# A change to a kernel

A Trainium2 kernel in Tile. Each change is traced through the code before it is run; then its result is given, and at the end why.

## The inputs

From the reference program:

~~~python
D_MODEL = 1024
BATCH = 1
SEQ = 512
DEPTH = 1
GRID_W = 64
CTX_LEN = 256
EPS = 1e-6
GLA_HEADS = 4
GLA_DK = D_MODEL // 2 // GLA_HEADS
GLA_DV = D_MODEL // GLA_HEADS
GLA_QK = GLA_HEADS * GLA_DK
GLA_V = GLA_HEADS * GLA_DV
GLA_RANK = 16
GLA_TAU = 16.0
GLA_CHUNK = 64
SSM_INNER = 2 * D_MODEL
SSM_HEADDIM = 64
SSM_HEADS = SSM_INNER // SSM_HEADDIM
SSM_GROUPS = 4
SSM_HPG = SSM_HEADS // SSM_GROUPS
SSM_STATE = 128
SSM_BC = SSM_GROUPS * SSM_STATE
SSM_CONV = 4
CONV_LEFT = 2
SSM_CONV_DIM = SSM_INNER + 2 * SSM_BC
SSM_CHUNK = 128
D_FF = ((8 * D_MODEL // 3 + 255) // 256) * 256
IN_WIDTHS = (GLA_QK, GLA_QK, GLA_V, GLA_V, GLA_RANK, GLA_RANK,
             SSM_INNER, SSM_INNER, SSM_BC, SSM_BC, SSM_HEADS, SSM_HEADS,
             D_MODEL, D_MODEL)
D_IN = sum(IN_WIDTHS)
_first_inputs = first_inputs
_narrow_inputs = first_inputs
DEPTH_2 = 2
HEAD_DIM = 64
A_GROUPS = 4
A_WIDTH = A_GROUPS * HEAD_DIM
A_CHUNK = 128
B_HEADS = 4
B_WIDTH = B_HEADS * HEAD_DIM
def setup_inputs(seed=0):
    out = dict(first_inputs(seed))
    for name, value in second_inputs(seed + 1).items():
        if name != "x":
            out[name + "_2"] = value
    return out
def setup_inputs(seed=0):
    import zlib
    import numpy as np
    out = dict(_drawn_inputs(seed))
    spreads = {}
    factors = {}
    for name, (base, spread) in spreads.items():
        noise = np.random.default_rng([zlib.crc32(name.encode()), seed]).standard_normal(out[name].shape)
        drawn = base * np.exp(spread * noise) if base else spread * noise
        out[name] = __import__('jax').numpy.asarray(drawn.astype(out[name].dtype))
    for name, factor in factors.items():
        out[name] = (out[name] * factor).astype(out[name].dtype)
    return out
~~~

## The kernel

This version passes the check below. Parts that the changes do not touch are left out, as marked.

~~~python
from contextlib import ExitStack, nullcontext
import numpy as np
import concourse.bass as bass
import concourse.tile as tile
from concourse import mybir
F32 = mybir.dt.float32
F32R = mybir.dt.float32r
BF = mybir.dt.bfloat16
I32 = mybir.dt.int32
AF = mybir.ActivationFunctionType
OP = mybir.AluOpType
PSUM = bass.MemoryType.PSUM
DRAM = bass.MemoryType.DRAM
P = 128
D = 1024
S = 512
CTX = 256
NK = D // P
FF = 2816
NF = FF // P
EPS = 1e-6
LN_EPS = 1e-5
ALPHA = 4.0 ** 0.25
_WIDTHS = [512, 512, 1024, 1024, 16, 16, 2048, 2048, 512, 512, 32, 32, 1024, 1024]
_NAMES = ["q", "k", "v", "r", "lrf", "lrb", "z", "xs", "bm", "cm", "dtf", "dtb", "ga", "gb"]
def _feat(w, nc=1):
    K, C = w.shape
    n = 128 * nc
    return np.ascontiguousarray(w.reshape(K // P, P, C // n, n).transpose(2, 1, 0, 3).reshape(C // n, P, K // P * n))
def _tok(w, kk, n):
    K, C = w.shape
    return np.ascontiguousarray(
        w.reshape(K // (P * kk), kk, P, C // n, n).transpose(3, 0, 2, 1, 4).reshape(C // n, K // (P * kk), P, kk * n))
def _col(v):
    return np.asarray(v).reshape(-1, P).T
def _pad(a, rows):
    a = np.asarray(a)
    return np.concatenate([a, np.zeros((rows - a.shape[0],) + a.shape[1:], a.dtype)], 0)
class _Pack:
    def __init__(self):
        self.at, self.parts, self.n = {}, [], 0
    def add(self, name, a):
        a = np.ascontiguousarray(a, dtype=np.float32)
        assert a.shape[0] == P and a.ndim == 2, (name, a.shape)
        self.at[name] = (self.n, a.shape[1])
        self.parts.append(a)
        self.n += a.shape[1]
def prep(x):
    A = {}
# ... lines 50 to 55 left out
    def cols(n, a=0, b=None):
        o, w = at[n]
        return w_in[:, o + a:o + (w if b is None else b)]
# ... lines 59 to 175 left out
    def __init__(self, *t):
        self.t = t
    def __getitem__(self, i):
        return self.t[i // 2][:, (i % 2) * 256:(i % 2) * 256 + 256]
def build(tc, I, out, at, dbg=None, stop=None):
    nc = tc.nc
    V, SC, G, PE = nc.vector, nc.scalar, nc.gpsimd, nc.tensor
    M_, A_, S_ = OP.mult, OP.add, OP.subtract
    es = ExitStack()
    cp = es.enter_context(tc.tile_pool(name="cp", bufs=1))
    wp = es.enter_context(tc.tile_pool(name="wp", bufs=3))
    dp = es.enter_context(tc.tile_pool(name="dp", bufs=1, space=DRAM))
    cnt = [0]
    pools = []
    def nm(s):
        cnt[0] += 1
        return f"{s}_{cnt[0]}"
    class phase:
        def __init__(self, name):
            self.name = name
        def __enter__(self):
            self.es = ExitStack()
            pools.append(self.es.enter_context(tc.tile_pool(name=self.name, bufs=1)))
            return pools[-1]
        def __exit__(self, *a):
            pools.pop()
            return self.es.__exit__(*a)
    pending, last, recent = {}, {}, [None]
    nosync = mybir.DependencyInfo(mybir.DependencyClass.NoSync, mybir.DependencyReason.DATA)
    def new(pool, shape, dt, tag, bufs):
        t = pool.tile(shape, dt, tag=tag, bufs=bufs, name=nm(tag))
        pending[t.tensor.name] = (id(pool), tag)
        return t
    def note(o, ins):
        key = pending.pop(o.tensor.name, None)
        if key is not None:
            if key in last:
                tc.add_manual_dep(ins.ins, last[key].name, nosync, reason="slot order")
            last[key] = ins.ins
        recent[0] = ins.ins.name
        return ins
    def T(shape, tag, bufs=1, dt=F32, pool=None):
        return new(pool or pools[-1], shape, dt, tag, bufs)
    def W(tag, bufs=1, n=512, pool=None):
        return T([P, n], tag, bufs, F32, pool)
    banks = []
    class psum:
        def __init__(self, **tags):
            self.tags = tags
            assert sum(tags.values()) <= 8
        def __enter__(self):
            self.es = ExitStack()
            self.pool = self.es.enter_context(tc.tile_pool(name=nm("ps"), bufs=1, space=PSUM))
            banks.append(self)
        def __exit__(self, *a):
            banks.pop()
            return self.es.__exit__(*a)
    def PS(tag="sm"):
        return new(banks[-1].pool, [P, 512], F32, tag, banks[-1].tags[tag])
    def act(o, i, f, bias=0.0, scale=1.0, acc=None):
        ins = SC.activation(o, i, f, bias=bias, scale=scale, **({"accum_out": acc} if acc is not None else {}))
        note(o, ins)
        if acc is not None:
            note(acc, ins)
    def copy(o, i, scale=1.0):
        note(o, SC.activation(o, i, AF.Copy, scale=scale))
    def tt(o, a, b, op, e=V):
        note(o, e.tensor_tensor(o, a, b, op=op))
    def ts(o, a, s1, s2, op0, op1=None, e=V):
        if op1 is None:
            note(o, e.tensor_scalar(o, a, s1, None, op0=op0))
        else:
            note(o, e.tensor_scalar(o, a, s1, s2, op0=op0, op1=op1))
    def stt(o, a, s, b, op0, op1, e=V):
        note(o, e.scalar_tensor_tensor(o, a, s, b, op0=op0, op1=op1))
    def mm(o, l, r, st, sp):
        return note(o, PE.matmul(o, l, r, start=st, stop=sp))
    def load(o, i):
        return note(o, nc.sync.dma_start(o, i))
    def memset(o, v):
        return note(o, V.memset(o, v))
    def recip(o, i):
        note(o, V.reciprocal(o, i))
    def scan(o, d0, d1):
        note(o, V.tensor_tensor_scan(o, d0, d1, 0.0, op0=M_, op1=A_))
    C = cp.tile([P, I["cols"].shape[1]], F32, name="C")
    load(C, I["cols"])
    KC = cp.tile([P, I["consts"].shape[1]], F32, name="KC")
    def col(n, a=0, b=None):
        o, w = at[1][n]
        return C[:, o + a:o + (w if b is None else b)]
    def con(n):
        o, w = at[3][n]
        return KC[:, o:o + w]
    ones_b = cp.tile([P, 2], BF, name="ones_b")
    memset(ones_b, 1.0)
    mhalf = cp.tile([P, 1], F32, name="mhalf")
    memset(mhalf, -0.5)
    def rsq(a):
        tt(a, a, mhalf.to_broadcast(list(a.shape)), OP.pow, e=G)
    ident = con("ident")
    def tr(o, i):
        p = i.shape[0]
        note(o, PE.transpose(o, i, ident[:p, :p]))
    def wload(src, n=1024):
        raw = new(wp, [P, n], F32, "wr", 3)
        i = load(raw, src)
        if late[0]:
            tc.add_manual_dep(i.ins, late[0], nosync, reason="not before")
        return raw
    late = [None]
    spare = [False]
    def feed(src, n=1024, soon=True, gate=None, e=V):
        with tc.high_priority() if soon else nullcontext():
# ... lines 290 to 295 left out
            if spare[0]:
                ts(hi, raw, 1.0, None, M_)
                tt(lo, raw, hi.bitcast(F32), S_, e=G)
            else:
                copy(hi, raw)
                tt(lo, raw, hi.bitcast(F32), S_, e=e)
        return hi, lo
    def split(src, hl):
        copy(hl[0], src)
        tt(hl[1], src, hl[0].bitcast(F32), S_)
    PACE = (3, 3, 3, 3, 5, 4, 4, 1)
    pace = []
    def mm3(o, L, R, st, sp):
        first = mm(o, L[0], R[0], st, False)
        if pace:
            tc.add_manual_dep(first.ins, pace.pop(0), nosync, reason="pace")
        mm(o, L[0], R[1], False, False)
        mm(o, L[1], R[0], False, sp)
    def tap(n, a):
        if dbg is not None and n in dbg:
            load(dbg[n], a)
    def c4(a, nch=4):
        return a.rearrange("p (c t) -> p c t", c=nch)
    def row_rs(rows, e=EPS):
        n = len(rows)
        ss = T([P, 8], "ss8", 2)
        for t in range(n):
            for j in range(2):
                sq = W("sq")
                act(sq, rows[t][j], AF.Square, acc=ss[:, 2 * t + j:2 * t + j + 1])
        rs = T([P, 4], "rs4", 2)
        v = ss.rearrange("p (t j) -> p t j", j=2)
        tt(rs[:, :n], v[:, :n, 0], v[:, :n, 1], A_)
        ts(rs[:, :n], rs[:, :n], 1.0 / D, e, M_, A_)
        rsq(rs[:, :n])
        return rs
    def row_T(rows, k):
        p = PS()
        for t in range(len(rows)):
            tr(p[:, t * P:(t + 1) * P], rows[t][k // 4][:, (k % 4) * P:(k % 4) * P + P])
        return p
    qp = es.enter_context(tc.tile_pool(name="qp", bufs=1))
    def cond_col(src, bias, cc, k0, plus, tag):
        r = qp.tile([P, NK], F32, name=tag)
        sums = []
        prev = recent[0]
        def late(i):
            tc.add_manual_dep(i.ins, prev, nosync, reason="not before")
        for j in range(2):
            acc = W("cacc", NC[0])
            late(memset(acc, 0.0))
            load(acc[0:1], bias[:, k0 + 512 * j:k0 + 512 * j + 512])
            for k in range(NK):
                w = W("cw", NC[1])
# ... lines 350 to 353 left out
            for i in range(2):
                copy(s2[:, i], acc)
                tt(s3 if i else acc, acc, s2[:, i], S_, e=G)
            sums.append([s2[:, 0], s2[:, 1], s3])
        yield None
# ... lines 359 to 365 left out
    def silu_cols(src, tag):
        c1, th = qp.tile([P, NK], F32, name=tag), qp.tile([P, NK], F32, name=tag + "t")
        act(th, src, AF.Tanh, scale=0.5)
        stt(th, th, 1.0, src, A_, M_)
        ts(c1, th, 0.5, None, M_)
        return [c1[:, k:k + 1] for k in range(NK)]
    def to_row(c, scale, name):
        t = qp.tile([P, NK], F32, name=name)
        ts(t, c, scale, None, M_)
        d = dp.tile([NK, P], F32, name=name + "d")
        load(d.rearrange("k p -> p k"), t)
        return d.rearrange("k p -> (k p)")[None, :].to_broadcast([P, D])
    def row(d, tag, bufs=1):
        r = W(tag, bufs, 1024)
        load(r, d)
        return r
    Cl = [qp.tile([P, I["cols0"].shape[1]], F32, name=f"C{l}") for l in range(2)]
    def lcol(l, n, a=0, b=None):
        o, w = at[2][n]
        return Cl[l][:, o + a:o + (w if b is None else b)]
    cc = silu_cols(col("c2").rearrange("p (k j) -> p k j", j=2)[:, :, 0], "cc1")
    def conditions():
        for l, src, bias, n0, gs in ((-1, I["wa"], I["ba"], 2, 0.5), (0, I["w2a0"], I["b2a0"], 0, 1.0),
                                     (1, I["w2a1"], I["b2a1"], 0, 1.0)):
            for i, n in list(enumerate(("sh1", "sc1", "g1", "sh2", "sc2", "g2")))[n0:]:
                for r in cond_col(src, bias, cc if l < 0 else cc2, 1024 * (i - n0), 1.0 if n[:2] == "sc" else 0.0,
                                  f"m{n}{l}"):
                    if r is not None:
                        mod[l, n] = to_row(r, gs, f"r{n}{l}") if n[0] == "g" else r
                    yield
    mod = {}
    parts = conditions()
    NC = [2, 2]
    def more(n):
        for _ in range(n):
            next(parts, None)
    hs = ExitStack()
    pe1 = ExitStack()
    ap = es.enter_context(tc.tile_pool(name="ap", bufs=1))
    pe1.enter_context(psum(acc=4, dtr=1, sm=3))
    hp = hs.enter_context(tc.tile_pool(name="hp", bufs=1))
    hT = [[T([P, S], "act", 25, F32R, ap) for i in range(2)] for k in range(NK)]
    RT = 1
# ... lines 409 to 412 left out
    with phase("start"):
# ... lines 414 to 425 left out
        def wa_load(b, hf):
            wa[b, hf] = W("wa", 3, 2048)
            late[0] = load(wa[b, hf], I["wa1"][b, hf]).ins.name
# ... lines 429 to 445 left out
        for b in range(4):
# ... lines 447 to 461 left out
            def c2(a):
                return a[:, ks][:, :, None].to_broadcast([P, 2, 2])
# ... lines 464 to 466 left out
            for i in range(2):
# ... lines 468 to 471 left out
                t = W("hm", 2)
                act(t, n, AF.Identity, bias=m[:, i, 0:1], scale=m[:, 2 + i, 0:1])
                split(t, hT[k])
                p = row_T(rows["ctx"], k)
# ... lines 476 to 479 left out
                ts(hC[k][0], t, 1.0, None, M_)
                tt(hC[k][1], t, hC[k][0].bitcast(F32), S_, e=G)
            for k in (2 * b, 2 * b + 1):
                for n, w in enumerate(first):
# ... lines 484 to 494 left out
    def ftile(src, ctx=False):
        w_ = feed(src)
        pl = PS("acc")
        pc = PS("acc") if ctx else None
        for k in range(NK):
            w = [a[:, k * P:(k + 1) * P] for a in w_]
            for i, j in ((0, 0), (0, 1), (1, 0)):
                st, sp = k == 0 and i + j == 0, k == NK - 1 and i == 1
                mm(pl, w[i], hT[k][j], st, sp)
                if ctx:
                    mm(pc[:, :CTX], w[i], hC[k][j], st, sp)
        return pl, pc
# ... lines 507 to 520 left out
    R = 64
    sp_oa = dp.tile([NK, P, S], F32, name="sp_oa")
    sp_ob = dp.tile([2 * NK, P, S], F32, name="sp_ob")
    sp_ga = dp.tile([NK, P, S], F32, name="sp_ga")
    sp_gb = dp.tile([NK, P, S], F32, name="sp_gb")
    sp_yb = dp.tile([NK, P, S], F32, name="sp_yb")
    NE, NL = 2, 1
    NH = 1
    NG = 7
    MS = (1, 2, 2, 2)
    GT0 = (0, 0, 0, 0)
    GT1 = (2, 2, 2, 0)
    def gate_tile(src, dst):
        pg, _ = ftile(src)
        t = W("evd", NE, pool=hp)
        act(t, pg, AF.Tanh, scale=0.5)
        load(dst, t)
    def load_T(src):
        r = []
        for k in range(NK):
            t = W("evl", NL, pool=hp)
            load(t, src[k])
            hl = [T([P, S], "act", 25, F32R, ap) for _ in range(2)]
            split(t, hl)
            r.append(hl)
        return r
    def gemm_T(src, rhs, tag="acc"):
        w_ = feed(src)
        p = PS(tag)
        for k in range(NK):
            mm3(p, [a[:, k * P:(k + 1) * P] for a in w_], rhs[k], k == 0, k == NK - 1)
        return p
    def spill(dst, p, tag="evs", bufs=1, scale=1.0):
        t = W(tag, bufs, pool=hp)
        copy(t, p, scale=scale)
        load(dst, t)
    def gla_B(h):
# ... lines 558 to 561 left out
        for d, ctx, v in parts:
            n = CTX if ctx else S
            p = PS()
            mm(p[:, :n], up[:, d, h * P:(h + 1) * P], low[:, S:] if ctx else low[:, :S], True, True)
            bias = col("gbb" if d else "gbf", h, h + 1)
            act(v, p[:, :n], AF.Abs, bias=bias)
            m.append(T([P, n // P, 129], f"B{d}{int(ctx)}", 2))
            memset(m[-1][:, :, 0:1], 0.0)
            ts(m[-1][:, :, 1:129], c4(p[:, :n], n // P), bias, 0.0, A_, OP.min)
        act(a, a, AF.Exp, scale=-1.0)
        act(a, a, AF.Ln, bias=1.0)
        for (d, ctx, v), b in zip(parts, m):
            nch = (CTX if ctx else S) // P
            tt(b[:, :, 1:129], b[:, :, 1:129], c4(v, nch), S_)
            f = b.rearrange("p c t -> p (c t)")
            scan(f, rm[:, :nch * 129], f)
        return m[0], m[2], m[1], m[3]
    def gla_dense(h, first=None):
        d = {}
        pq = first[0] if first else ftile(I["w_qk"][h, 0])[0]
        d["q"] = W("q", 2)
        copy(d["q"], pq, scale=float(P) ** -0.5)
        pk, pkc = first[1:] if first else ftile(I["w_qk"][h, 1], ctx=True)
        d["k"] = W("k", 2)
        copy(d["k"], pk)
        d["kc"] = W("kc", 1, CTX)
        copy(d["kc"], pkc[:, :CTX])
        (v0, v1), vc = ttile(I["w_v"][h], ctx=True)
        d["v"], d["vc"] = _Rows(W("v0", 2), W("v1", 2)), _Rows(W("vc"))
        for t, b in zip(d["v"].t + d["vc"].t, (v0, v1, vc)):
            copy(t, b)
        return d
    def gla_gate(h, d):
        rp, _ = ttile(I["w_r"][h])
        d["g"] = _Rows(W("g0"), W("g1"))
        for i in range(2):
            t = d["g"].t[i]
            act(t, rp[i], AF.Tanh, scale=0.5)
            stt(t, t, 1.0, rp[i], A_, M_)
    def gla_scan(h, d):
        Bf, Bb, Cf, Cb = d["B"]
        q, k, v = d["q"], d["k"], d["v"]
        Sf = _Rows(W("Sf0"), W("Sf1"))
        Sb = _Rows(W("Sb0"), W("Sb1"))
        e128 = T([P, 12], "e128", 2)
        act(e128[:, 0:4], Bf[:, :, 128], AF.Exp, scale=1 / 16)
        act(e128[:, 4:8], Bb[:, :, 128], AF.Exp, scale=1 / 16)
        act(e128[:, 8:10], Cf[:, :, 128], AF.Exp, scale=1 / 16)
        act(e128[:, 10:12], Cb[:, :, 128], AF.Exp, scale=1 / 16)
        def decayed(dirn, ctx):
            n, nch = (CTX, 2) if ctx else (S, 4)
            e = W("ex", 2)[:, :n]
            if dirn == 0:
                B = Cf if ctx else Bf
                tt(c4(e, nch), B[:, :, 128:129].to_broadcast([P, nch, P]), B[:, :, 1:129], S_)
                act(e, e, AF.Exp, scale=1 / 16)
            else:
                B = Cb if ctx else Bb
                act(c4(e, nch), B[:, :, 0:128], AF.Exp, scale=1 / 16)
            tt(e, e, d["kc"] if ctx else k, M_)
            pt = PS()
            for c in range(nch):
                tr(pt[:, c * P:(c + 1) * P], e[:, c * P:(c + 1) * P])
            kt = W("kt", 2)[:, :n]
            copy(kt, pt[:, :n])
            return kt
        def state(kt, c, vv):
            p = PS()
            mm(p[:, :256], kt[:, c * P:(c + 1) * P], vv[c], True, True)
            return p[:, :256]
        kt = decayed(0, True)
        u0 = W("u0", 1, 256)
        copy(u0, state(kt, 0, d["vc"]))
        stt(Sf[0], u0, e128[:, 9:10], state(kt, 1, d["vc"]), M_, A_)
        kt = decayed(1, True)
        u1 = W("u0", 1, 256)
        copy(u1, state(kt, 1, d["vc"]))
        stt(Sb[3], u1, e128[:, 10:11], state(kt, 0, d["vc"]), M_, A_)
        kt = decayed(0, False)
        for c in range(3):
            stt(Sf[c + 1], Sf[c], e128[:, c:c + 1], state(kt, c, v), M_, A_)
        kt = decayed(1, False)
        for c in (3, 2, 1):
            stt(Sb[c - 1], Sb[c], e128[:, 4 + c:5 + c], state(kt, c, v), M_, A_)
        att = W("att")
        p = PS()
        for c in range(4):
            sl = slice(c * P, (c + 1) * P)
            mm(p[:, sl], k[:, sl], q[:, sl], True, True)
        copy(att, p, scale=2.0)
        for m in (64, 32, 16, 8, 4, 2, 1):
            nb = P // (2 * m)
            def halves(a):
                return a.rearrange("p c (b w t) -> p c b w t", w=2, t=m)
            ek = W("ek", 3)
            eq = W("eq", 3)
            kh, qh = halves(c4(ek)), halves(c4(eq))
            fx, fi = halves(Bf[:, :, 0:128]), halves(Bf[:, :, 1:129])
            bx = halves(Bb[:, :, 0:128])
            sh = [P, 4, nb, m]
            pf = fx[:, :, :, 1, 0:1].to_broadcast(sh)
            pb = bx[:, :, :, 1, 0:1].to_broadcast(sh)
            tt(kh[:, :, :, 0], pf, fi[:, :, :, 0], S_)
            tt(kh[:, :, :, 1], bx[:, :, :, 1], pb, S_)
            tt(qh[:, :, :, 1], fi[:, :, :, 1], pf, S_)
            tt(qh[:, :, :, 0], pb, bx[:, :, :, 0], S_)
            act(ek, ek, AF.Exp, scale=1 / 16)
            act(eq, eq, AF.Exp, scale=1 / 16)
            tt(ek, ek, k, M_)
            tt(eq, eq, q, M_)
            p = PS()
            for c in range(4):
                sl = slice(c * P, (c + 1) * P)
                mm(p[:, sl], ek[:, sl], eq[:, sl], True, True)
            V.copy_predicated(c4(att), lv[m].bitcast(I32)[:, None, :].to_broadcast([P, 4, P]), c4(p))
        qf = W("ek", 3)
        qb = W("eq", 3)
        act(c4(qf), Bf[:, :, 1:129], AF.Exp, scale=1 / 16)
        tt(qf, qf, q, M_)
        tt(c4(qb), Bb[:, :, 128:129].to_broadcast([P, 4, P]), Bb[:, :, 0:128], S_)
        act(qb, qb, AF.Exp, scale=1 / 16)
        tt(qb, qb, q, M_)
        on = _Rows(W("on0"), W("on1"))
        for hf in range(2):
            po = PS()
            for cc in range(2):
                c = 2 * hf + cc
                sl = slice(c * P, (c + 1) * P)
                o = po[:, cc * 256:(cc + 1) * 256]
                mm(o, att[:, sl], v[c], True, False)
                mm(o, qf[:, sl], Sf[c], False, False)
                mm(o, qb[:, sl], Sb[c], False, True)
            ss = T([P, 2], "ss", 2)
            for cc in range(2):
                sq = W("sq")
                act(sq[:, :256], po[:, cc * 256:(cc + 1) * 256], AF.Square, acc=ss[:, cc:cc + 1])
            ts(ss, ss, 4.0 / 256, 4 * EPS, M_, A_)
            rsq(ss)
            for cc in range(2):
                c = 2 * hf + cc
                stt(on[c], po[:, cc * 256:(cc + 1) * 256], ss[:, cc:cc + 1], d["g"][c], M_, M_)
        for j in range(2):
            pt = PS()
            for c in range(4):
                tr(pt[:, c * P:(c + 1) * P], on[c][:, j * P:(j + 1) * P])
            spill(sp_oa[2 * h + j], pt, scale=col("gnw", j, j + 1))
    def ssd_steps():
        nA = T([R, 1], "nA")
        act(nA, col("alog")[:R], AF.Exp)
        ts(nA, nA, -1.0, None, M_)
        e6 = T([R, 6], "e6")
        for n, o, nch in ((S, 0, 4), (CTX, S, 2)):
            raw, bias = lrT[:R, o:o + n], col("dtb")[:R]
            e, u, l, r = [W(*i)[:R, :n] for i in (("ex", 2), ("ex", 2), ("kt", 2), ("kt", 2))]
            act(e, raw, AF.Abs, bias=bias)
            act(e, e, AF.Exp, scale=-1.0)
            ts(u, e, 1.0, None, A_)
            act(l, u, AF.Ln)
            ts(r, u, -1.0, None, A_)
            tt(e, e, r, S_)
            recip(u, u)
            tt(e, e, u, M_)
            tt(l, l, e, A_)
            dt = W("att")[:R, :n]
            ts(dt, raw, bias, 0.0, A_, OP.max)
            tt(dt, dt, l, A_)
            a = T([P, 2 * (S + CTX)], "ga")[:R, :nch * 129].rearrange("p (c t) -> p c t", t=129)
            memset(a[:, :, 0:1], 0.0)
            ts(a[:, :, 1:129], c4(dt, nch), nA, None, M_)
            ac = T([P, 4, 129], "B00", 2)[:R, :nch]
            scan(ac.rearrange("p c t -> p (c t)"), rm[:R, :nch * 129], a.rearrange("p c t -> p (c t)"))
            if nch == 4:
                load(sp_A, ac.rearrange("p c t -> p (c t)"))
            act(e6[:, 0 if nch == 4 else 4:4 if nch == 4 else 6], ac[:, :, 128], AF.Exp)
            X, Q, E1, E2 = [c4(W(*t)[:R, :n], nch) for t in (("ek", 3), ("eq", 3), ("on0",), ("on1",))]
            copy(X[0:32], ac[0:32, :, 1:129])
            copy(X[32:64], ac[32:64, :, 0:128])
            tt(Q, ac[:, :, 128:129].to_broadcast([R, nch, P]), X, S_)
            act(E1, X, AF.Exp)
            act(E2, Q, AF.Exp)
            w, it = [c4(W(t, 3)[:R, :n], nch) for t in ("ek", "eq")]
            d3 = c4(dt, nch)
            tt(w[0:32], d3[0:32], E2[0:32], M_)
            tt(w[32:64], d3[32:64], E1[32:64], M_)
            if nch == 4:
                ts(Q, d3, 1e-37, None, OP.max)
                act(Q, Q, AF.Ln)
                tt(X[0:32], X[0:32], Q[0:32], S_)
                tt(X[32:64], X[32:64], Q[32:64], A_)
                copy(it[0:32], E1[0:32])
                copy(it[32:64], E2[32:64])
                for c2 in range(2):
                    pt = PS()
                    for cc in range(2):
                        for i, a_ in enumerate((X, d3, it, w)):
                            tr(pt[:, (cc * 4 + i) * R:(cc * 4 + i + 1) * R], a_[:, 2 * c2 + cc])
                    copy(TM[:, 2 * c2:2 * c2 + 2].rearrange("p a b c -> p (a b c)"), pt)
            else:
                pt = PS()
                for c in range(2):
                    tr(pt[:, c * R:(c + 1) * R], w[:, c])
                copy(TC.rearrange("p a b -> p (a b)"), pt[:, :2 * R])
        load(sp_e, e6)
        load(EA.rearrange("p a b -> p (a b)"), sp_e.rearrange("a b -> (a b)")[None, :].to_broadcast([P, R * 6]))
        load(dsk, I["dsk"].to_broadcast([P, 32]))
        ts(cwh.rearrange("p a b -> p (a b)"), col("cw"), 0.5, None, M_)
        ts(cbh, col("cb"), 0.5, None, M_)
    sp_A = dp.tile([R, 516], F32, name="sp_A")
    sp_e = dp.tile([R, 6], F32, name="sp_e")
    TM = hp.tile([P, 4, 4, R], F32, name="TM")
    TC = hp.tile([P, 2, R], F32, name="TC")
    EA = hp.tile([P, R, 6], F32, name="EA")
    dsk = hp.tile([P, 32], F32, name="dsk")
    cwh = hp.tile([P, 24, 4], F32, name="cwh")
    cbh = hp.tile([P, 24], F32, name="cbh")
    with phase("gla"):
        lrT = T([P, S + CTX], "lrT")
        copy(lrT[:R, :S], pl[0][:R, :])
        copy(lrT[:R, S:], pc[0][:R])
        q4 = [slice(32 * i, 32 * i + 32) for i in range(4)]
        up = T([P, 2, 512], "up", 1, F32R)
        u2 = up.rearrange("p a b -> p (a b)")
        raw = T([P, 2 * (S + CTX)], "ga")[:32, :1024]
        load(raw, I["up"])
        for i in (0, 1):
            copy(u2[q4[i]], raw)
        for i in (2, 3):
            tt(u2[q4[i]], raw, u2[q4[0]].bitcast(F32), S_, e=G)
        low = T([P, S + CTX], "low", 1, F32R)
        for o, src in ((low[:, :S], pl[0]), (low[:, S:], pc[0][:, :CTX])):
            for i in (2, 0):
                copy(o[q4[i]], src[q4[2]])
            for i in (1, 3):
                tt(o[q4[i]], src[q4[2]], o[q4[2]].bitcast(F32), S_)
        lvm = T([P, 7, P], "lvm")
        load(lvm.rearrange("p a b -> p (a b)"), I["lvm"])
        rm = T([P, 516], "rm")
        load(rm, I["rm"])
        lv = {m: lvm[:, i] for i, m in enumerate((64, 32, 16, 8, 4, 2, 1))}
        ssd_steps()
        spare[0] = True
        B = gla_B(0)
        gates = iter([(I["w_ga"][j], sp_ga[j]) for j in range(NK)] + [(I["w_gb"][j], sp_gb[j]) for j in range(NG)])
        for h in range(4):
            d = gla_dense(h, (pl[1], pl[2], pc[2]) if h == 0 else None)
            gla_gate(h, d)
            for _ in range(GT0[h]):
                gate_tile(*next(gates))
            d["B"] = B
            if h < 3:
                B = gla_B(h + 1)
            gla_scan(h, d)
            for _ in range(GT1[h]):
                gate_tile(*next(gates))
        for g_ in gates:
            gate_tile(*g_)
    spare[0] = False
    if stop == "gla":
        hs.close()
        pe1.close()
        with phase("tap"):
            for i in range(NK):
                t = W("t")
                load(t, sp_oa[i])
                tap(f"oT{i}h", t)
        es.close()
        return
    def hb(a, n=8):
        return a[:, :, None].to_broadcast([P, n, 64])
    def h8(a):
        return a.rearrange("p (h w) -> p h w", w=64)
    def conv(p, ct, n, width, tag="th", bufs=2):
        a = W("cv", 2, pool=hp)[:, :n]
        act(a, p, AF.Identity, bias=cbh[:, ct:ct + 1], scale=cwh[:, ct, 2:3])
        av = a.rearrange("p (r w) -> p r w", w=width)
        pv = p.rearrange("p (r w) -> p r w", w=width)
        for tap_, d in ((0, 2), (1, 1), (3, -1)):
            o = av[:, :, d:] if d > 0 else av[:, :, :width + d]
            i = pv[:, :, :width - d] if d > 0 else pv[:, :, -d:]
            stt(o, i, cwh[:, ct, tap_:tap_ + 1], o, M_, A_)
        th = W(tag, bufs)[:, :n]
        act(th, a, AF.Tanh)
        stt(th, th, 1.0, a, A_, M_)
        return th
    def transposed(o, i, nch):
        pt = PS("dtr")
        for c in range(nch):
            tr(pt[:, c * P:(c + 1) * P], i[:, c * P:(c + 1) * P])
        copy(o, c4(pt[:, :nch * P], nch))
    def ssd_dense(g):
        d = {}
        U = I["w_bcx"][g]
        pl, pc = ftile(U[0], ctx=True)
        bm = conv(pl, 16 + g, S, 64, "bm", 1)
        bc = conv(pc[:, :CTX], 16 + g, CTX, CTX)
        d["bt"] = W("bt", 2)
        transposed(c4(d["bt"]), bm, 4)
        btc = W("btc", 1, CTX)
        transposed(c4(btc, 2), bc, 2)
        pl, _ = ftile(U[1])
        d["cm"] = conv(pl, 20 + g, S, 64, "cm", 2)
        pt = PS("dtr")
        for c in range(4):
            sl = slice(c * P, (c + 1) * P)
            mm(pt[:, sl], bm[:, sl], d["cm"][:, sl], True, True)
        d["cb"] = W("cb")
        copy(d["cb"], pt)
        d["xh"] = T([P, 4, 512], "xh", 2)
        xc = T([P, 2, 512], "xc")
        for i in range(4):
            pl, pc = ftile(U[2 + i], ctx=True)
            o = slice(i * P, (i + 1) * P)
            transposed(d["xh"][:, :, o], conv(pl, 4 * g + i, S, 64), 4)
            transposed(xc[:, :, o], conv(pc[:, :CTX], 4 * g + i, CTX, CTX), 2)
        d["Sf"], d["Sb"] = W("Sf", 2), W("Sb3")
        for f, (c0, c1), s_ in ((0, (0, 1), d["Sf"]), (1, (1, 0), d["Sb"])):
            rows = slice(32 * f + 8 * g, 32 * f + 8 * g + 8)
            for c in (c0, c1):
                w = W("wd")
                tt(h8(w), h8(xc[:, c]), hb(TC[:, c, rows]), M_, e=G)
                pu = PS("dtr")
                mm(pu, btc[:, c * P:(c + 1) * P], w, True, True)
                if c == c0:
                    tt(h8(s_), h8(pu), hb(EA[:, rows, 4 + c1]), M_)
                else:
                    tt(s_, s_, pu, A_)
        return d
    def ssd_z(g, d):
        d["sz"] = T([P, 4, 512], "sz")
        for j in range(2):
            pl, _ = ttile(I["w_z"][2 * g + j])
            for b in range(2):
                th = W("th", 2)
                act(th, pl[b], AF.Tanh, scale=0.5)
                stt(d["sz"][:, 2 * b:2 * b + 2, j * 256:(j + 1) * 256], th.rearrange("p (t w) -> p t w", t=2), 1.0,
                    pl[b].rearrange("p (t w) -> p t w", t=2), A_, M_)
    def ssd_scan(g, d):
        f8, b8 = slice(8 * g, 8 * g + 8), slice(32 + 8 * g, 40 + 8 * g)
        cb = d["cb"]
        t = W("w")
        tt(c4(t), c4(cb), ident[:, None, :].to_broadcast([P, 4, P]), M_)
        cbd = T([P, 4], "cbd")
        note(cbd, V.tensor_reduce(cbd, c4(t), axis=mybir.AxisListType.X, op=A_))
        before = mL.bitcast(I32)[:, None, :].to_broadcast([P, 4, P])
        def step(c, rows, St, tag, bufs):
            w = W("w")
            tt(h8(w), h8(d["xh"][:, c]), hb(TM[:, c, 3, rows]), M_, e=G)
            p = PS()
            mm(p, d["bt"][:, c * P:(c + 1) * P], w, True, True)
            n = W(tag, bufs)
            tt(h8(n), h8(St), hb(EA[:, rows, c]), M_)
            tt(n, n, p, A_)
            return n
        Sb = {3: d["Sb"]}
        for c in (3, 2, 1):
            Sb[c - 1] = step(c, b8, Sb[c], f"Sb{c - 1}", 1)
        Sf = d["Sf"]
        ons = []
        for c in range(4):
            sl = slice(c * P, (c + 1) * P)
            x = d["xh"][:, c]
            py = PS()
            for hf in range(2):
                fr = slice(8 * g + 4 * hf, 8 * g + 4 * hf + 4)
                br = slice(32 + 8 * g + 4 * hf, 36 + 8 * g + 4 * hf)
                rf, rb = [W(t, 3, 516).rearrange("p (h t) -> p h t", h=4) for t in ("rf", "rb")]
                for r_, rw in ((rf, fr), (rb, br)):
                    load(r_, sp_A[rw, c * 129:(c + 1) * 129][None].to_broadcast([P, 4, 129]))
                e1, e2 = rf[:, :, 1:129], rb[:, :, 0:128]
                tt(e1, e1, TM[:, c, 0, fr][:, :, None].to_broadcast([P, 4, P]), S_)
                tt(e2, TM[:, c, 0, br][:, :, None].to_broadcast([P, 4, P]), e2, S_, e=G)
                V.copy_predicated(e1, before, e2)
                act(e1, e1, AF.Exp)
                tt(e1, e1, cb[:, sl][:, None, :].to_broadcast([P, 4, P]), M_)
                for h in range(4):
                    o = slice((4 * hf + h) * 64, (4 * hf + h) * 64 + 64)
                    mm(py[:, o], e1[:, h], x[:, o], True, True)
            a1, a2 = W("a1", 4), W("a2")
            pf = PS()
            mm(pf, d["cm"][:, sl], Sf, True, True)
            tt(h8(a1), h8(pf), hb(TM[:, c, 2, f8]), M_)
            pb = PS()
            mm(pb, d["cm"][:, sl], Sb[c], True, True)
            tt(h8(a2), h8(pb), hb(TM[:, c, 2, b8]), M_)
            tt(a1, a1, a2, A_, e=G)
            a2 = W("a2")
            own = T([P, 8], "own", 2)
            stt(own, TM[:, c, 1, b8], cbd[:, c:c + 1], dsk[:, f8], M_, A_)
            tt(h8(a2), h8(x), hb(own), M_, e=G)
            tt(a1, a1, a2, A_, e=G)
            tt(a1, a1, py, A_)
            tt(a1, a1, d["sz"][:, c], M_)
            if c < 3:
                Sf = step(c, f8, Sf, "Sf", 2)
            ss = T([P, 1], "ss1", 2)
            sq = T([P, 512], "sq", 1, BF)
            act(sq, a1, AF.Square, acc=ss)
            ts(ss, ss, 1.0 / 512, 4 * EPS, M_, A_)
            rsq(ss)
            ts(a1, a1, ss, None, M_)
            ons.append(a1)
        for i in range(4):
            pt = PS()
            for c in range(4):
                tr(pt[:, c * P:(c + 1) * P], ons[c][:, i * P:(i + 1) * P])
            spill(sp_ob[4 * g + i], pt, scale=col("snw", 4 * g + i, 4 * g + i + 1))
    with phase("ssd"):
        mL = T([P, P], "mL")
        load(mL, I["mL"])
        for g in range(4):
            d = ssd_dense(g)
            if g == 0:
                for j in range(NG, NG + NH):
                    gate_tile(I["w_gb"][j], sp_gb[j])
            more(MS[g])
            ssd_z(g, d)
            ssd_scan(g, d)
        more(8 - sum(MS))
        NC[:] = 2, 4
        for j in range(NG + NH, NK):
            gate_tile(I["w_gb"][j], sp_gb[j])
        oa = load_T(sp_oa)
        for j in range(NK):
            p = gemm_T(I["w_pa"][j], oa)
            t, u = W("evd", NE, pool=hp), W("evd", NE, pool=hp)
            load(t, sp_ga[j])
            stt(u, t, 1.0, p, A_, M_)
            load(sp_ga[j], u)
        ob = load_T(sp_ob[:NK])
        for j in range(NK):
            spill(sp_yb[j], gemm_T(I["w_pb"][0, j], ob), "evd", NE)
        ob = load_T(sp_ob[NK:])
    if stop == "ssd":
        hs.close()
        pe1.close()
        with phase("tap"):
            for i in range(16):
                t = W("t")
                load(t, sp_ob[i])
                tap(f"ob{i}", t)
        es.close()
        return
    hs.close()
    pe1.close()
    es.enter_context(psum(acc=2, sm=2, tp=1, o=1, ab=1, o2=1))
    bp = es.enter_context(tc.tile_pool(name="bp", bufs=1))
    pools.append(bp)
    B0, B1, B2 = ("tp", "o", "ab", "o2"), ("acc", "acc", "sm", "sm"), ("acc", "acc", "ab", "o2")
    def pair(tag="act"):
        return [T([P, S], tag, *((25, F32R, ap) if tag == "act" else (16, F32R, bp))) for _ in range(2)]
    def f32slot():
        return T([P, S], "act", 25, F32, ap)
    def fslot(dt=F32):
        return T([P, S], "f", 8, dt)
    x = [[W("x", 8) for _ in range(2)] for _ in range(4)]
    K2 = T([P, I["consts2"].shape[1]], "K2")
    def con2(n):
        o, w = at[4][n]
        return K2[:, o:o + w]
    def tok(a, t):
        return [b[:, t * P:(t + 1) * P] for b in a]
    def gemm_R(src, lhs, use, tags, toks=(0, 1, 2, 3), gate=None, kept=None):
        nu = len(lhs) // 2
        units = [(n, u) for n in range(2) for u in range(nu)]
        if kept:
            units = units[1:] + units[:1]
        left, b, again = [nu, nu], {}, dict(kept or {})
        for n, u in units:
            if n not in b:
                b[n] = [PS(g) for g in tags[n]]
            w_ = again.get((n, u)) or feed(src[n, u], gate=None if gate is None else gate[:, n * 512:(n + 1) * 512])
            if kept is not None and (n, u) != (0, 0):
                kept[n, u] = w_
            for i, t in enumerate(toks):
                for kk in range(2):
                    mm3(b[n][i], lhs[2 * u + kk](t), [a[:, kk * 512:kk * 512 + 512] for a in w_],
                        left[n] == nu and kk == 0, left[n] == 1 and kk == 1)
            left[n] -= 1
            if not left[n]:
                for i, t in enumerate(toks):
                    use(t, n, b[n][i])
    def by_tok(pairs):
        return [lambda t, a=a: tok(a, t) for a in pairs]
    def add_gated(g, e=G):
        def use(t, n, p):
            u = W("gx", 2)
            tt(u, p, g[:, n * 512:(n + 1) * 512], M_)
            tt(x[t][n], x[t][n], u, A_, e=e)
        return use
    def add_scaled(g):
        def use(t, n, p):
            u = W("gx", 2)
            tt(u, p, g[:, n * 512:(n + 1) * 512], M_)
            stt(x[t][n], x[t][n], ALPHA, u, M_, A_)
        return use
    def plus(t, n, p):
        tt(x[t][n], x[t][n], p, A_)
    def plus_scaled(t, n, p):
        stt(x[t][n], x[t][n], ALPHA, p, M_, A_)
    def fold(g, b, sc, sh):
        s_ = T([P, NK], "fs")
        tt(s_, g, sc, M_)
        if b is None:
            return s_, sh
        t_ = T([P, NK], "ft")
        tt(t_, b, sc, M_)
        tt(t_, t_, sh, A_)
        return s_, t_
    def rms_rows(t, e=EPS):
        ss = T([P, 2], "ss2", 2)
        for j in range(2):
            sq = W("ro")
            act(sq, x[t][j], AF.Square, acc=ss[:, j:j + 1])
        rs = T([P, 1], "rs1", 2)
        tt(rs, ss[:, 0:1], ss[:, 1:2], A_)
        ts(rs, rs, 1.0 / D, e, M_, A_)
        rsq(rs)
        return rs
    def rms_first(t):
        rs = rms_rows(t)
        r = []
        for n in range(2):
            r.append(f32slot())
            ts(r[n], x[t][n], rs, None, M_)
        return r
    def rms_last(t):
        rs = rms_rows(t)
        for n in range(2):
            ts(x[t][n], x[t][n], rs, None, M_)
        return x[t]
    def ln_stats(t):
        st = T([P, 2, 6], "bst", 2)
        for n in range(2):
            note(st, V.bn_stats(st[:, n], x[t][n]))
        mv = T([P, 2], "bmv", 2)
        note(mv, V.bn_aggr(mv, st))
        rs = T([P, 1], "brs", 2)
        ts(rs, mv[:, 1:2], LN_EPS, None, A_)
        rsq(rs)
        return mv, rs
    def ln_rows(t):
        e = SC if t == 1 else V
        mv, rs = ln_stats(t)
        if e is SC:
            mr = T([P, 1], "bmr", 2)
            ts(mr, mv[:, 0:1], rs, -1.0, M_, M_)
            for n in range(2):
                act(x[t][n], x[t][n], AF.Identity, bias=mr, scale=rs)
        else:
            for n in range(2):
                ts(x[t][n], x[t][n], mv[:, 0:1], rs, S_, M_)
        return x[t]
    class First:
        def __init__(self, srcs):
            self.srcs = srcs
        def half(self, hh, i):
            if i == 0:
                self.w = [feed(s, e=G) for s in self.srcs]
                self.p = [PS(g) for g in ("acc", "acc", "sm")]
            for w_, p in zip(self.w, self.p):
                for k in range(NK):
                    o = slice(i * 256, i * 256 + 256)
                    mm3(p[:, o], [a[:, k * P:(k + 1) * P] for a in w_], [a[:, o] for a in hh[k]],
                        k == 0 and i == 0, k == NK - 1 and i == 1)
    def fold_pair(hh, rows, s_, t_, i, tags):
        o = slice(i * 256, i * 256 + 256)
        for kp in range(4):
            p = PS(tags[kp % len(tags)])
            for kk in range(2):
                k = 2 * kp + kk
# ... lines 1132 to 1134 left out
            for kk in range(2):
                k, c = 2 * kp + kk, slice(kk * 256, kk * 256 + 256)
                act(u[:, c], p[:, c], AF.Identity, bias=t_[:, k:k + 1], scale=s_[:, k:k + 1])
                split(u[:, c], [a[:, o] for a in hh[k]])
    def boundary(src, lhs, gate, tags, norm, fs, tag, first, after=None, trs=(("sm",), ("tp", "o"))):
# ... lines 1140 to 1156 left out
        return hh
    def row_affine(gr, br):
        def use(t):
            for n in range(2):
                tt(x[t][n], x[t][n], gr[:, n * 512:(n + 1) * 512], M_, e=G)
                if br is not None:
                    tt(x[t][n], x[t][n], br[:, n * 512:(n + 1) * 512], A_, e=G)
        return use
    def bcast(src):
        r = W("row", 3, 1024)
        load(r, src)
        return r
    def ln_affine(l, which):
        return row_affine(bcast(I[f"{which}_g{l}"].to_broadcast([P, D])), bcast(I[f"{which}_b{l}"].to_broadcast([P, D])))
    def ffn(tile_, src, add0, add1, gate, cond, *rest, **kw):
        for i, (a, b) in enumerate(((0, 12), (12, 18), (18, 22))):
            gu = []
            for j in range(a, b):
                gu.append(tile_(j))
                if cond and j % 3 == 0 and j < 21:
                    more(2 if 0 < j < 18 else 1)
            if i < 2:
                gemm_R(src[:, a // 2:], by_tok(gu), add0 if i == 0 else add1, (B0, B1))
            else:
                return boundary(src[:, a // 2:], lambda i: by_tok(gu), gate, (B1, B0), *rest, **kw)
    def dump(n=0):
        for t in range(4):
            for n in range(2):
                if dbg:
                    load(dbg["x1"][:, t, n * 512:(n + 1) * 512], x[t][n])
        es.close()
# ... lines 1188 to 1210 left out
    def tiles(first, src_a, src_b, hh, j):
        r = []
        for i, s in enumerate((src_a[j], src_b[j])):
            r.append(first.p[2 * j + i] if 2 * j + i < 3 else gemm_T(s, hh, tag=("acc", "sm")[i]))
        return r
    def ffn1(j):
        pg, pu = tiles(first, I["w_g"], I["w_u"], hh, j)
        t = fslot()
        act(t, pg, AF.Tanh, scale=0.5)
        stt(t, t, 1.0, pg, A_, M_)
        tt(t, t, pu, M_)
        hl = pair("act" if 8 <= j < 12 or j >= 18 else "act2")
        split(t, hl)
        return hl
    g2 = bcast(mod[-1, "g2"])
    fnw = bcast(I["fnw"].to_broadcast([P, D]))
    def mixer_first(l):
        return First([I[f"w2c{l}"][i] for i in range(3)])
# ... lines 1229 to 1234 left out
    def g64(a):
        return a.rearrange("p (g w) -> p g w", w=64)
    def norm64(a, gg, bb):
# ... lines 1238 to 1240 left out
        ts(st[:, 0:8], st[:, 0:8], 1.0 / 64, None, M_)
        tt(g64(a), g64(a), b8(st[:, 0:8]), S_)
        sq = W("ro")
        tt(sq, a, a, M_, e=G)
# ... lines 1245 to 1251 left out
    def ttile2(srcs, hh):
        pl = [PS("acc"), PS("acc")]
        for u in range(2):
            w_ = feed(srcs[u])
            for kk in range(4):
                for t in (0, 2, 1, 3):
                    o = pl[t // 2][:, (t % 2) * 256:(t % 2) * 256 + 256]
                    k = 4 * u + kk
                    mm3(o, [a[:, t * P:(t + 1) * P] for a in hh[k]], [a[:, kk * 256:(kk + 1) * 256] for a in w_],
                        k == 0 and t % 2 == 0, k == NK - 1 and t % 2 == 1)
        return pl
    def layer(l, hh, first):
# ... lines 1264 to 1271 left out
        def compress(n):
# ... lines 1273 to 1295 left out
            copy(hb_, hid[n][:, 31:32])
            act(hid[n], hid[n], AF.Gelu_apprx_tanh, bias=hb_)
            yield
        between = [s_ for n in "kv" for s_ in [compress(n)] * 3]
        half = [slice(0, 64), slice(64, 128)]
        qT, kT = [], []
        for i in range(6):
# ... lines 1303 to 1306 left out
            else:
                kh = [T([P, S], "act", 25, F32R, ap) for _ in range(2)]
                kl = T([P, S], "act", 25, F32R, ap)
                for gi in range(2):
                    for o in (gi, 1 - gi):
                        copy(kh[gi][half[o]], p[half[gi]])
                    tt(kl[half[gi]], p[half[gi]], kh[gi][half[gi]].bitcast(F32), S_)
                kT.append((kh, kl))
            next(between[i])
# ... lines 1316 to 1325 left out
        VB = T([P, 2, 4, 64], "VB")
# ... lines 1327 to 1351 left out
        for t in range(3):
            y = yc[t].pop()
            yc[t].extend(T([P, S], "act", 25, F32R, ap) for _ in range(2))
            copy(yc[t][0], y)
            tt(yc[t][1], y, yc[t][0].bitcast(F32), S_, e=G)
        pace.extend(s for i, s in enumerate(steps) for _ in range(PACE[i // 8]))
        *_, (ya, yb) = ab
# ... lines 1359 to 1385 left out
        def last_rows(i):
            for t in (2 * i, 2 * i + 1):
                with tc.high_priority():
                    mv, rs = ln_stats(t)
                for n in range(2):
                    c = slice(n * 512, (n + 1) * 512)
                    if i or n:
                        stt(x[t][n], x[t][n], mv[:, 0:1], rg[:, c], S_, M_)
                        stt(x[t][n], x[t][n], rs, rb[:, c], M_, A_)
                    else:
                        mr = T([P, 1], "bmr", 2)
                        ts(mr, mv[:, 0:1], rs, -1.0, M_, M_)
                        act(x[t][n], x[t][n], AF.Identity, bias=mr, scale=rs)
                        tt(x[t][n], x[t][n], rg[:, c], M_, e=G)
                        tt(x[t][n], x[t][n], rb[:, c], A_, e=G)
                    load(out[t * P:(t + 1) * P, c], x[t][n])
        ffn(*args, False, last_rows, None, None, None)
    def nsa(l, t, qT, kT, vt, gt, kcT, VB, steps, behind):
# ... lines 1404 to 1406 left out
        for r in range(4):
            for gi in range(2):
                hi = qs[half[gi], 4 * gi + r]
                copy(hi, qT[r][half[gi], sl])
                tt(qs[half[1 - gi], 4 * gi + r], qT[r][half[gi], sl], hi.bitcast(F32), S_)
        cm = con2("CM")[:, t * 32:t * 32 + 32][:, None, :].to_broadcast([P, 8, 32])
        den = T([P, 3, 8], "den", 2)
# ... lines 1414 to 1416 left out
        g4 = lambda a, r: a.rearrange("p (g r) -> p g r", g=2)[:, :, r:r + 2]
        def weights(br, r0):
            es_ = {}
            for r in (r0, r0 + 1):
                for gi in range(2):
                    h = 4 * gi + r
                    p = PS()
                    kh, kl = kT[br]
                    s = mm(p[:, :n], qs[:, h], kh[gi][:, :n], True, False)
                    mm(p[:, :n], qs[half[gi], h], kl[half[gi], :n], False, True)
# ... lines 1427 to 1431 left out
                    e = es_[gi, r] = f32slot()
                    act(e[:, :n], p[:, :n], AF.Exp, bias=mx, scale=-1.0, acc=den[:, 1 + br, h:h + 1])
            w4 = g4(wgt[:, 1 + br], r0)
            recip(w4, g4(den[:, 1 + br], r0))
            tt(w4, w4, g4(wb[:, 1 + br], r0), M_)
            for (gi, r), e in es_.items():
                h = 4 * gi + r
                w = wgt[:, 1 + br, h:h + 1]
                if r % 2:
                    act(e[:, :n], e[:, :n], AF.Identity, scale=w)
                else:
                    tt(e[:, :n], e[:, :n], w.to_broadcast([P, n]), M_, e=G)
            return br, r0, es_
        def values(br, r0, es_):
            for c in range(t + 1):
                p2 = PS(("tp", "sm")[c % 2])
                for gi in range(2):
                    for r in range(2):
                        tr(p2[:, (2 * gi + r) * P:(2 * gi + r + 1) * P], es_[gi, r0 + r][:, c * P:(c + 1) * P])
                eT = f32slot()
                copy(eT, p2)
                for gi in range(2):
                    o = br * P + 64 * gi
                    mm(po[half[gi], r0 * P:r0 * P + 256], vt[c][:, o:o + 64], eT[:, gi * 256:gi * 256 + 256], False,
                       br == 1 and r0 == 2 and c == t)
        def compressed():
            s3 = W("cs", 1, 256)
# ... lines 1459 to 1464 left out
            ng = T([P, 32], "cng", 1)
            ts(ng, con2("CM")[:, t * 32:t * 32 + 32], 1.0, 1e30, S_, M_)
            tt(v3, v3, ng[:, None, :].to_broadcast([P, 8, 32]), A_)
            mx = T([P, 8], "cmx", 2)
            note(mx, V.tensor_reduce(mx, v3, axis=mybir.AxisListType.X, op=OP.max))
            tt(v3, v3, mx[:, :, None].to_broadcast([P, 8, 32]), S_)
            act(s3, s3, AF.Exp)
            note(den, V.tensor_reduce(den[:, 0], v3, axis=mybir.AxisListType.X, op=A_))
            recip(wgt[:, 0], den[:, 0])
# ... lines 1474 to 1489 left out
        compressed()
        for br, r0 in ((0, 2), (1, 0), (1, 2)):
            v_, w_ = w_, weights(br, r0)
            values(*v_)
        def rest():
            values(*w_)
            if t < 3:
                y.append(f32slot())
                copy(y[0], po)
            else:
                y.extend(T([P, S], "act", 25, F32R, ap) for _ in range(2))
                split(po, y)
        return y, rest
    def mixer_ab(l, hh):
        lnr = {}
        def lnrow(n):
            lnr[n] = W("lnr" + n[-1], 1, 256)
            load(lnr[n], I[f"{n}{l}"].to_broadcast([P, 256]))
# ... lines 1508 to 1531 left out
        def turned(p, b):
            t1, t2, ro = W("gx", 2), W("gx", 2), W("ro")
            for o, n in ((t1, "COS"), (t2, "SIN")):
                k = con2(n)[:, b * 64:b * 64 + 64].rearrange("p (t i) -> p t i", t=2)
                v3 = lambda a: a.rearrange("p (t h i) -> p t h i", t=2, i=32)
                tt(v3(o), v3(p), k[:, :, None, :].to_broadcast([P, 2, 8, 32]), M_)
            v1, v2, vo = [a.rearrange("p (h s i) -> p h s i", s=2, i=32) for a in (t1, t2, ro)]
            tt(vo[:, :, 0], v1[:, :, 0], v2[:, :, 1], S_)
            tt(vo[:, :, 1], v2[:, :, 0], v1[:, :, 1], A_)
            return ro
        def pairs(o, ro, scale):
            q = PS("ab")
            for i in range(4):
                tr(q[:, i * P:(i + 1) * P], ro[:, i * P:(i + 1) * P])
            copy(o, q, scale=scale)
# ... lines 1547 to 1604 left out
    def ffn2(l, first, hh, j):
        r = []
        for i, (jj, p) in enumerate(zip((j, NF + j), tiles(first, I[f"w2u{l}"], I[f"w2u{l}"][NF:], hh, j))):
            a = fslot()
            cw = cwl[l][:, 3 * jj:3 * jj + 3]
            act(a, p, AF.Identity, bias=cbl[l][:, jj:jj + 1], scale=cw[:, 2:3])
            stt(a[:, 1:], p[:, :S - 1], cw[:, 1:2], a[:, 1:], M_, A_)
            stt(a[:, 2:], p[:, :S - 2], cw[:, 0:1], a[:, 2:], M_, A_)
# ... lines 1613 to 1636 left out
def kernel(**inputs):
# ... lines 1638 to 1642 left out
    for name, a in arrays.items():
        feeds[f"in_{name}_dram"] = a
        I[name] = nc.dram_tensor(f"in_{name}_dram", a.shape, mybir.dt.from_np(a.dtype), kind="ExternalInput").ap()
    out = nc.dram_tensor("out_0_dram", (S, D), F32, kind="ExternalOutput").ap()
# ... lines 1647 to 1651 left out
~~~

## The check

Each version is built for the chip and then run in the instruction-level simulator with its race detector on. The run must end, and the outputs must be finite and agree with the reference within bounds. A version can fail by a data race, a semaphore race, a deadlock, NaN or inf, wrong values, a read of memory that it has not written, or a refusal by the build. The simulator fills memory that was never written with NaN and refuses most reads of bytes that still belong to an earlier tile. Tile gives a tile its slot at its first write; tiles of one tag take their slots in the order in which the code first writes them, while other ready work may be reordered; a deadlock over slots is found when the kernel is built. The race detector takes semaphore waits and drains, with what follows from them, as order. Queue order serves between TensorE's matmuls and transposes, except in the row-tile case below; on another engine it does not order a compute instruction's write after an earlier compute instruction's read, whatever the distance. It also counts as data races, when nothing orders them, two engines on one PSUM bank and 32-partition quadrant, reads included; two matmuls from different row tiles of one tiling mode into one bank and quadrant; and two Pool instructions in which different Q7 cores both read or both write the same 16 partitions, the cores being counted from each operand's start partition. A wait on an engine's compute instruction covers its earlier compute instructions. Most reads of SBUF or PSUM bytes last written under another tensor's name are refused, padding included.

## Change 1, to the kernel above

~~~diff
--- before.py
+++ after.py
@@ -746,7 +746,7 @@
             if nch == 4:
                 ts(Q, d3, 1e-37, None, OP.max)
                 act(Q, Q, AF.Ln)
-                tt(X[0:32], X[0:32], Q[0:32], S_)
+                tt(X[0:32], Q[0:32], X[0:32], S_)
                 tt(X[32:64], X[32:64], Q[32:64], A_)
                 copy(it[0:32], E1[0:32])
                 copy(it[32:64], E2[32:64])
@@ -928,10 +928,11 @@
                 for r_, rw in ((rf, fr), (rb, br)):
                     load(r_, sp_A[rw, c * 129:(c + 1) * 129][None].to_broadcast([P, 4, 129]))
                 e1, e2 = rf[:, :, 1:129], rb[:, :, 0:128]
-                tt(e1, e1, TM[:, c, 0, fr][:, :, None].to_broadcast([P, 4, P]), S_)
-                tt(e2, TM[:, c, 0, br][:, :, None].to_broadcast([P, 4, P]), e2, S_, e=G)
+                for h in range(4):
+                    act(e1[:, h], e1[:, h], AF.Exp, bias=TM[:, c, 0, fr][:, h:h + 1])
+                for h in range(4):
+                    act(e2[:, h], e2[:, h], AF.Exp, bias=TM[:, c, 0, br][:, h:h + 1], scale=-1.0)
                 V.copy_predicated(e1, before, e2)
-                act(e1, e1, AF.Exp)
                 tt(e1, e1, cb[:, sl][:, None, :].to_broadcast([P, 4, P]), M_)
                 for h in range(4):
                     o = slice((4 * hf + h) * 64, (4 * hf + h) * 64 + 64)
@@ -958,7 +959,7 @@
             act(sq, a1, AF.Square, acc=ss)
             ts(ss, ss, 1.0 / 512, 4 * EPS, M_, A_)
             rsq(ss)
-            ts(a1, a1, ss, None, M_)
+            act(a1, a1, AF.Identity, scale=ss)
             ons.append(a1)
         for i in range(4):
             pt = PS()
~~~

### Trace

1. Hunks in order.
 - `ssd_steps`, `nch == 4` only: rows 0:32 of X become Q − X instead of X − Q. These reach `TM[:, :, 0, 0:32]` by transpose.
 - `ssd_scan`, inner hf loop: the Vector subtract on e1 (tag rf) and the Pool subtract on e2 (tag rb) become four ScalarE Exps each, with TM columns as bias. The Exp after `copy_predicated` is gone.
 - `ssd_scan`, end of chunk: `ts(a1, a1, ss, None, M_)` on VectorE becomes a ScalarE Identity with `scale=ss`.
 - No tag, shape, PSUM tile or explicit semaphore changes.

2. Does the sign flip match every reader? X[0:32] held A_s − ln dt and now holds ln dt − A_s. Index 0 of TM is read only through `TM[:, c, 0, fr]` and `TM[:, c, 0, br]`; the other uses take 1, 2 and 3. With fr at g=0, hf=0 being 0:4, e1 was A_t − (A_s − ln dt) and is now A_t + (ln dt − A_s): the same exponent. At g=3, hf=1, fr is 28:32, still within the flipped rows. br runs from 32:36 to 60:64, which are not flipped; there e2 was TM − A_t and is now −1·A_t + TM. Both agree algebraically.

3. Is the in-place subtract legal? Q[0:32] and X[0:32] both start at partition 0 in SBUF, and the output equals the second input element for element. Q's preceding writer is `act(Q, Q, AF.Ln)`, a dependency Tile sees. Nothing new is unwritten.

4. Are the Exp operands legal? `e1[:, h]` is [P,128] inside [P,4,129], beginning at 129h+1 elements, 4-byte aligned. The bias `TM[:, c, 0, fr][:, h:h + 1]` is [P,1] float32 in SBUF. ScalarE accepts per-partition bias pointers and an immediate scale of −1. For h=0, h=1 and h=3 the ranges are 1:129, 130:258 and 388:516, inside the 516 loaded by `load(r_, ...)`. For e2 they are 0:128, 129:257 and 387:515. All were loaded, under the same tile names.

5. Is anything unordered? Each Exp follows the DMA into rf or rb, `V.copy_predicated(e1, before, e2)` follows all eight, and the multiplication by cb follows on VectorE. All are tile accesses, so Tile generates their waits. Slots are taken by the loads, whose order has not moved. The removed Exp stood between the predicated copy and the multiply; both are now VectorE instructions with a read-after-write between them, a dependency Tile tracks. No PSUM is touched.

6. Does the final scaling hold? ss is written by Square's accumulator, then `ts`, then Pool `rsq`, and only then read as Identity's scale. That chain also places the a1 write after Square's read of a1. An Identity with a pointer scale multiplies as before. `ons` transposes a1 afterwards. This closes.

7. Exp now precedes selection: can its argument be large? The scan gives A as a cumulative sum of `ts(a[:, :, 1:129], c4(dt, nch), nA, None, M_)`, with nA = −exp(alog) and dt a softplus, so A decreases along t. In e1 the partition is s and the free index t. For t ≥ s, A_t − A_s + ln dt ≤ ln dt. For t=0, s=127 it is A_0 − A_127 + ln dt, the positive sum of |nA|·dt over 127 tokens. In the middle, t=0, s=64 sums 64 tokens. The old code overwrote this half before exponentiating.

8. How large is that sum? Float32 Exp overflows above about 88.7. With |nA| = 1 an average dt of about 0.7 suffices; with |nA| = 8 about 0.09; with 16 about 0.044. The draws of alog and dtb are not printed, but 32 forward and 32 backward heads over four chunks must all stay below. Common decay settings exceed that in some head. No clamp closes it: the clamp in `ts(Q, d3, 1e-37, None, OP.max)` bounds ln dt from below only.

9. The same for e2: the exponent A_excl[s] + ln dt − A_excl[t] is bounded for t < s and grows for t ≥ s. At s=0, t=127 it reaches the same size. So each Exp can write inf into its discarded triangle.

10. Does the inf reach an output? `copy_predicated` selects e2 where mL is set, and e1 keeps its bounded half elsewhere. A true selection removes every inf before cb multiplies, so output values would remain right. An inf nevertheless stands in rf and rb as an instruction result. The Trainium skill does not say how the check treats a discarded infinity.

11. Weighing: operands, order and algebra close. The remaining fault is the overflow of Exp over the unselected triangles, likely with ordinary decay rates and met at the first overflowing head. The forecast is an inf on the way; a pass remains possible if decays are mild or discarded infinities are tolerated, since the selection closes the values.

Verdict before the run: it produces NaN or inf (chance of passing: 38 in 100).

### Result

The version produced NaN or inf.

~~~text
NonfiniteError: dt.float32@rf_835_4717_set+1:[[516, 128], [1, 128]]_acted has 3221 nonfinite elements, 19.659423828125%
~~~

## Trying a fix

Steps 7 and 8 found it. The message names `rf`, start element 1, [516, 128] by [1, 128]: `e1[:, h]` at h = 0. Its 3221 bad elements are 19.66% of 16384, fewer than the 8128 with t < s. Exponentiation must follow selection; the affine work can stay on ScalarE.

~~~diff
--- before.py
+++ after.py
@@ -930,8 +930,9 @@
                 e1, e2 = rf[:, :, 1:129], rb[:, :, 0:128]
                 for h in range(4):
-                    act(e1[:, h], e1[:, h], AF.Exp, bias=TM[:, c, 0, fr][:, h:h + 1])
+                    act(e1[:, h], e1[:, h], AF.Identity, bias=TM[:, c, 0, fr][:, h:h + 1])
                 for h in range(4):
-                    act(e2[:, h], e2[:, h], AF.Exp, bias=TM[:, c, 0, br][:, h:h + 1], scale=-1.0)
+                    act(e2[:, h], e2[:, h], AF.Identity, bias=TM[:, c, 0, br][:, h:h + 1], scale=-1.0)
                 V.copy_predicated(e1, before, e2)
+                act(e1, e1, AF.Exp)
                 tt(e1, e1, cb[:, sl][:, None, :].to_broadcast([P, 4, P]), M_)
                 for h in range(4):
~~~

Identity leaves the unselected triangles as large but finite sums. `copy_predicated` then replaces them, and the one Exp sees only exponents bounded by ln dt. The flipped TM rows and both ScalarE biases remain, as does the scaling by `ss`. No tile or slot is added, and Tile tracks each handover. What remains is a fault later in the run that the early stop hid, perhaps in the final scaling; that seems unlikely. Chance of passing: 90 in 100.

The patched version passed the check.

The run confirms that the patched version passes with the sign flip, both ScalarE biases and the Identity scaling in place; it was not run on a chip. The patch cures the fault: no unselected exponent is evaluated. It gives up the change's folding of Exp into the bias instructions, so ScalarE gets one instruction more per `hf` pass than in the failing version. No hunk was tested alone.

## Why change 1 failed

The rule is the check's: a nonfinite result of a ScalarE activation fails the version, even one due to be overwritten. Before the change, Exp ran only after `V.copy_predicated(e1, before, e2)` had replaced the unbounded half.

A chip would probably lose nothing: Exp commutes with an elementwise selection, and the Exp of the selected values is finite. This rests on the code and on a plain select.

The trace in hindsight. The forecast was right. Step 7 decided it, by seeing that Exp now runs before the selection; step 8 set the size, and its figures recount: 88.7 / 127 is about 0.70, or 0.087 for rate 8 and 0.044 for rate 16, leaving ln dt aside. It rested on unprinted draws of `alog` and `dtb`; the message settles that they overflow in `e1`. Step 10's doubt about a discarded infinity is settled too: the check stops on it. Step 9's matching overflow in `e2` is not what the message reports, and the patched version does not have it. The sign flip and the Identity scaling, closed in steps 2 and 6, also stand in the patched version.

To carry over. When a change moves Exp ahead of a predicated selection, bound its argument over the elements that the selection will discard too, because this check rejects an infinity in a ScalarE activation's result.
